# A change to a kernel

A Trainium2 kernel in raw Bass. Each change is traced through the code before it is run; then its result is given, and at the end why.

## The inputs

From the reference program:

~~~python
D_MODEL = 1024
BATCH = 1
SEQ = 512
DEPTH = 2
DEC_BATCH = 8
DEC_SEQ = 4
PAST_LEN = 1024
PAGE_SIZE = 128
W_CONV = D_MODEL // 4
W_POOL = D_MODEL // 4
W_ATTN = D_MODEL - W_CONV - W_POOL
N_HEADS = 8
HEAD_DIM = W_ATTN // N_HEADS
CONV_WIDTH = 3
POOL_WINDOWS = (2, 4, 8, 16)
POOL_GROUP = W_POOL // len(POOL_WINDOWS)
POOL_PREV = max(POOL_WINDOWS) - 1
IDX_HEADS = 8
IDX_DIM = 64
TOPK_MAX = 256
NUM_BUCKETS = 32
MAX_DISTANCE = 128
D_FF = ((8 * D_MODEL // 3 + 127) // 128) * 128
Q_BLOCK = 128
EPS = 1e-6
SPLITS = (W_CONV, W_CONV, W_CONV, W_POOL, W_ATTN, W_ATTN, W_ATTN, IDX_HEADS * IDX_DIM, IDX_DIM, IDX_HEADS)
D_IN = sum(SPLITS)
kernel_name = "hymba_conv_pool_dsa_macaron_step"
_drawn_inputs = setup_inputs
def setup_inputs(seed: int = 0) -> dict:
    key = jax.random.key(seed)
    ks = jax.random.split(key, 32)
    n_pages = PAST_LEN // PAGE_SIZE
    n_used = DEC_BATCH * n_pages
    n_phys = n_used + max(1, n_used // 4)
    f32 = jnp.float32
    def nrm(k, shape, scale=1.0):
        return jax.random.normal(k, shape, f32) * scale
    def gain(k, shape):
        return 1.0 + 0.01 * jax.random.normal(k, shape, f32)
    page_table = jax.random.permutation(ks[7], n_phys)[:n_used].reshape(DEC_BATCH, n_pages).astype(jnp.int32)
    return {
        'x_prompt': nrm(ks[0], (BATCH, SEQ, D_MODEL)),
        'x_sample': nrm(ks[1], (DEC_BATCH, DEC_SEQ, D_MODEL)),
        'cache_k': nrm(ks[2], (DEPTH, n_phys, PAGE_SIZE, N_HEADS, HEAD_DIM)),
        'cache_v': nrm(ks[3], (DEPTH, n_phys, PAGE_SIZE, N_HEADS, HEAD_DIM)),
        'cache_kidx': nrm(ks[4], (DEPTH, n_phys, PAGE_SIZE, IDX_DIM)),
        'state_conv': nrm(ks[5], (DEPTH, DEC_BATCH, CONV_WIDTH - 1, W_CONV)),
        'state_pool': nrm(ks[6], (DEPTH, DEC_BATCH, POOL_PREV, W_POOL)),
        'page_table': page_table,
        'norm_ffn1': gain(ks[8], (DEPTH, D_MODEL)),
        'ffn1_gate': nrm(ks[9], (DEPTH, D_MODEL, D_FF), D_MODEL ** -0.5),
        'ffn1_up': nrm(ks[10], (DEPTH, D_MODEL, D_FF), D_MODEL ** -0.5),
        'ffn1_down': nrm(ks[11], (DEPTH, D_FF, D_MODEL), D_FF ** -0.5),
        'norm_mix': gain(ks[12], (DEPTH, D_MODEL)),
        'w_in': nrm(ks[13], (DEPTH, D_MODEL, D_IN), D_MODEL ** -0.5),
        'conv_w': nrm(ks[14], (DEPTH, CONV_WIDTH, W_CONV), 0.5),
        'pool_w': nrm(ks[15], (DEPTH, len(POOL_WINDOWS), POOL_GROUP, POOL_GROUP), POOL_GROUP ** -0.5),
        'pool_scale': gain(ks[16], (DEPTH, W_POOL)),
        'w_o': nrm(ks[17], (DEPTH, D_MODEL, D_MODEL), D_MODEL ** -0.5),
        'norm_ffn2': gain(ks[18], (DEPTH, D_MODEL)),
        'ffn2_gate': nrm(ks[19], (DEPTH, D_MODEL, D_FF), D_MODEL ** -0.5),
        'ffn2_up': nrm(ks[20], (DEPTH, D_MODEL, D_FF), D_MODEL ** -0.5),
        'ffn2_down': nrm(ks[21], (DEPTH, D_FF, D_MODEL), D_FF ** -0.5),
        'rel_bias': nrm(ks[22], (NUM_BUCKETS, N_HEADS), 0.5),
        'norm_final': gain(ks[23], (D_MODEL,)),
    }
def setup_inputs(seed=0):
    import zlib
    import numpy as np
    out = dict(_drawn_inputs(seed))
    spreads = {}
    factors = {'norm_ffn1': 4.194,
     'norm_mix': 2.67,
     'pool_scale': 8.0,
     'norm_ffn2': 8.0,
     'norm_final': 5.796}
    for name, (base, spread) in spreads.items():
        noise = np.random.default_rng([zlib.crc32(name.encode()), seed]).standard_normal(out[name].shape)
        drawn = base * np.exp(spread * noise) if base else spread * noise
        out[name] = __import__('jax').numpy.asarray(drawn.astype(out[name].dtype))
    for name, factor in factors.items():
        out[name] = (out[name] * factor).astype(out[name].dtype)
    return out
~~~

## The kernel

This version passes the check below. Parts that the changes do not touch are left out, as marked.

~~~python
from contextlib import ExitStack
import numpy as np
import concourse.bass as bass
from concourse import mybir
F32 = mybir.dt.float32
F32R = mybir.dt.float32r
I32 = mybir.dt.int32
ACT = mybir.ActivationFunctionType
ALU = mybir.AluOpType
ds = bass.ds
P = 128
D, SEQ, DEPTH, DB, DT, PAST, PAGE = 1024, 512, 2, 8, 4, 1024, 128
DFF, NH, HD, IH, ID = 2816, 8, 64, 8, 64
WC, WP, WA = 256, 256, 512
# ... lines 15 to 25 left out
QB = SEQ // P
# ... lines 27 to 140 left out
S_IN = 2 + 5 * DEPTH
WT_OPS = 19
def trunk(nc, a):
    ctx = ExitStack()
    with ctx:
        sem_n = [0]
        def sem(name):
            sem_n[0] += 1
            return ctx.enter_context(nc.semaphore(name))
# ... lines 150 to 197 left out
        kn_stage = at("kn_stage", [P, 4, WA], r_whi)
        kn_last = at("kn_last", [DB * DT, WA], r_whi + 8192)
# ... lines 200 to 218 left out
        vn = at("vn", [P, 5, WA], r_vn)
# ... lines 220 to 227 left out
        vecs = at("vecs", [P, DEPTH * 32 + 8], region((DEPTH * 32 + 8) * 4))
# ... lines 229 to 234 left out
        cut = at("cut", [64, 4], region(32))
# ... lines 236 to 239 left out
        relx = at("relx", [32, DT, P], r_cz + 2048)
        epsb = at("epsb", [P, 1], region(32))
        pt_sb = at("pt_sb", [1, DB * NPG], region(DB * NPG * 4), I32)
        vrows = at("vrows", [P, P], r_cz + 4096)
        srow = at("srow", [P, 2, WC], r_vn + 4096)
        r_stage = r_cat + 4 * TOK * 4 + 4096
        tail_st = at("tail_st", [47, 2, P], r_stage + 1280)
        conv_st = at("conv_st", [6 * DB, 2, 2 * P], r_stage + 2304)
        ki_st = at("ki_st", [P, 5, ID], r_stage)
        cat_hi = lambda c: h_lo[:, c, :] if c < 4 else h_hi[:, c, :]
        cat_lo = lambda c: h_lo[:, c + 4, :] if c < 4 else h_hi[:, c - 4, :]
        C = lambda name, rows=P, n=None, off=0: cst[0:rows, CO[name] + off:CO[name] + off + (n or _CW[name])]
        ident = C('ident')
        halves = lambda ap: ap.rearrange("p (a b) -> p a b", a=2)
        WOFF = {1: 0, 2: 2 * P, 3: 5 * P}
        ps = ctx.enter_context(nc.psum_tensor("ps", [P, 8, 512], F32))
        pair = lambda p, rows=P, n=HT: ps[0:rows, 2 * p:2 * p + 2, 0:n]
        gain = lambda l, ph, c: vecs[:, l * 32 + 8 * ph + c:l * 32 + 8 * ph + c + 1]
        lvec = lambda l, off: vecs[:, l * 32 + off:l * 32 + off + 1]
        loaded = [sem(f"raw_loaded{r}") for r in range(RAW_SLOTS)]
        units_hi = sem("units_hi")
        units_split = sem("units_split")
        tiles = sem("tiles")
        x_updates = sem("x_updates")
        sq_done, ssum_done = sem("sq_done"), sem("ssum_done")
        sum_mm, root_done, rms_done = sem("square_sum_mm"), sem("rms_root_done"), sem("rms_done")
        final_mm, final_root, final_rms = sem("final_sum_mm"), sem("final_root_done"), sem("final_rms_done")
        gr_done, up_done = sem("gate_scaled_done"), sem("up_scaled_done")
        normed_done, hhi_done, h_ready = sem("normed_done"), sem("hhi_done"), sem("h_ready")
        gained = sem("gained")
        h_odd = sem("h_odd_ready")
        silu_done, gu_done = sem("silu_done"), sem("gu_done")
        acthi_done, act_ready = sem("acthi_done"), sem("act_ready")
        s_ident, s_cst = sem("identity_loaded"), sem("constants_loaded")
        s_in, s_rel, s_oh, s_scr = sem("start_loads"), sem("rel_bias_loaded"), sem("onehots_loaded"), sem("bias_scratch")
        s_xrow = [sem(f"xrow{t}") for t in range(5)]
        zeroed, relx_done, tp_done = sem("zeroed"), sem("relx_done"), sem("tp_done")
        vecs_done, st_loaded, pw_loaded, st_done = sem("vecs_done"), sem("st_loaded"), sem("pw_loaded"), sem("st_done")
        z_done, wt_done, relu_done, iacc_done = sem("z_done"), sem("wt_done"), sem("relu_done"), sem("iacc_done")
        kidx_loaded = sem("kidx_loaded")
        kit_done, score_mm, srelu_done, sc_done = sem("kit_done"), sem("score_mm"), sem("srelu_done"), sem("sc_done")
        topk, masks_done, swapped = sem("topk_steps"), sem("masks_done"), sem("best_swapped")
        pool_chain = sem("pool_chain")
        ucx_done, d_done, qz_done = sem("ucx_done"), sem("d_done"), sem("qz_done")
        tail_done, pm_done, kin_done = sem("tail_done"), sem("pm_done"), sem("kin_done")
        kn_done, vn_done = sem("k_natural_done"), sem("v_natural_done")
        k_loaded = [sem(f"k_loaded{n}") for n in range(4)]
        v_loaded = [sem(f"v_loaded{n}") for n in range(6)]
        ring_act, ring_dve = sem("ring_emptied_act"), sem("ring_emptied_dve")
        logit_mm = sem("logit_mm")
        slog_done, sexp_done, snorm_done = sem("slog_done"), sem("sexp_done"), sem("snorm_done")
        sout_mm = sem("sout_mm")
        own_done = sem("own_done")
        strip_loaded = sem("strip_loaded")
# ... lines 294 to 300 stand in the diff
        def hold(eng, who, s, v):
            eng.wait_ge(s, v)
            eng.sem_inc(passed[who], 1)
        def unit0(l, ph):
            return l * U_LAYER + (0, U_FFN, U_FFN + U_MIX)[ph]
        def tile0(l, ph):
            return l * T_LAYER + T_START + (0, T_FFN, T_FFN + T_MIX)[ph]
        def x0(l, ph):
            return l * X_LAYER + X_START + (0, 8 * FB, 8 * FB + 8, X_LAYER)[ph]
        def T(l, name):
            return tile0(l, 1) + MIX_NO[name] + 1
        def norm_no(l, ph):
            return l * 3 + ph
        def raw_loads(l, ph, i, c):
            twice = 16 if c % 3 < 2 else 0
            before = (0, U_FFN, U_FFN + U_MIX)[ph] // 3
            return l * (16 * (U_LAYER // 3) + twice) + 32 * i + 16 * (before + c // 3 + 1) + (twice if ph else 0)
        TAIL = SEQ - 15
        NEWROWS = DB * DT
        rows_of = lambda t: P if t < 4 else NEWROWS
        CONV_TAPS, POOL_SC = 24, 30
        block = ctx.enter_context(nc.Block())
        @block.sync
        def _(sp):
            def load(l, ph, i, c, dst, src):
                hold(sp, "sp", units_split, unit0(l, ph) + 6 * i + c + 1)
                sp.dma_start(dst, src).then_inc(loaded[c % 3], 16)
            def k_rows(c):
                return raw[:, c % 3, :].rearrange("p (k n) -> p k n", k=KC)
            def index_pages(l, b, pgs):
                for pg in pgs:
                    page = sp.value_load(pt_sb[0:1, ds(b * NPG + pg, 1)], min_val=0, max_val=last_page)
                    sp.dma_start(kipages[:, pg, ds(b, 1), :].rearrange("p o d -> p (o d)"), a['cache_kidx'][l, page, :, :]).then_inc(kidx_loaded, 16)
            def ffn(l, f):
                ph = 2 * f
                gate, up = (a[f'ffn{f + 1}_{n}'].rearrange("l (k p) f -> l p k f", p=P) for n in ('gate', 'up'))
                down = a[f'ffn{f + 1}_down']
                def gate_up(i, j, c0):
                    for n, w in enumerate((gate, gate, up, up)):
                        load(l, ph, j, c0 + n, k_rows(c0 + n), w[l, :, :, ds(i * 256 + P * (n % 2), P)])
                def down_rows(i, j, c0):
                    for m in range(2):
                        load(l, ph, j, c0 + m, raw[:, (c0 + m) % 3, :], down[l, ds(i * 256 + m * P, P), :])
                gate_up(0, 0, 0)
                if f == 0:
                    with sp.Fori(0, DB) as j:
                        gate_up(j + 1, j, 4)
                        hold(sp, "sp", tiles, tile0(l, 0) + 1)
                        index_pages(l, j, range(0, NPG // 2))
                        if l == 0:
                            hold(sp, "sp", tp_done, 3)
                            sp.dma_start(a['scratch'][:, ds(16 * j, 16), :], tp_sb[:, :].unsqueeze(1).to_broadcast([NH, 16, NTP])).then_inc(s_scr, 16)
                        down_rows(j, j, 8)
                        index_pages(l, j, range(NPG // 2, NPG))
                with sp.Fori(0 if f else DB, FB - 1) as j:
                    gate_up(j + 1, j, 4)
                    down_rows(j, j, 8)
                down_rows(FB - 1, 0, U_FFN - 2)
            def x_rows(t):
                src = (a['x_prompt'][0, t * P:(t + 1) * P, :] if t < 4
                       else a['x_sample'].rearrange("b t d -> (b t) d"))
                sp.dma_start(yst[0:rows_of(t), t, :], src).then_inc(s_xrow[t], 16)
            sp.dma_start(cst[:, 0:P], a['consts'][:, 0:P]).then_inc(s_ident, 16)
            for t in range(5):
                x_rows(t)
            w_in = a['w_in'].rearrange("l (k p) f -> l p k f", p=P)
            w_o = a['w_o'].rearrange("l (k p) f -> l p k f", p=P)
            ck, cv = (a[n].rearrange("l n p h d -> l n p (h d)") for n in ('cache_k', 'cache_v'))
            last_page = a['cache_k'].shape[1] - 1
            first_col = dict(QI=C_QI, CG=C_CG, XIN=C_XIN, BG=C_BG, U=C_U, Q=C_Q, K=C_K, V=C_V)
            page_no = {}
            def pages(l, u, dst, src, s, keep=False):
                for q in range(4):
                    at_ = (4 * (u // NPG) + q) * NPG + u % NPG
                    page = page_no.pop(at_, None)
                    if page is None:
                        page = sp.value_load(pt_sb[0:1, at_:at_ + 1], min_val=0, max_val=last_page)
                    if keep:
                        page_no[at_] = page
                    sp.dma_start(dst[:, q, :], src[l, page, :, :]).then_inc(s, 16)
            for l in range(DEPTH):
                ffn(l, 0)
                if l == 0:
# ... lines 384 to 389 stand in the diff
                    r = 64 * (g % 2)
                    sp.dma_start(pw[r:r + 64, g // 2, r:r + 64], a['pool_w'][l, g, :, :]).then_inc(pw_loaded, 16)
                for c in range(4):
                    k0, s = 4 * (c % 2), raw[:, c % 3, 0:512].rearrange("p (k n) -> p k n", k=4)
                    if c < 2:
                        load(l, 1, 0, c, s[:, :, 0:ID], w_in[l, :, k0:k0 + 4, C_KI:C_KI + ID])
                        sp.dma_start(s[:, :, ID:2 * ID], w_in[l, :, k0:k0 + 4, C_KI:C_KI + ID]).then_inc(loaded[c % 3], 16)
                    else:
                        load(l, 1, 0, c, s, w_in[l, :, k0:k0 + 4, D_IN - P:D_IN])
                def z_unit(n):
                    f0 = first_col[Z_TILES[n][:-1]] + P * int(Z_TILES[n][-1])
                    load(l, 1, 0, n + 2, k_rows(n + 2), w_in[l, :, :, f0:f0 + P])
                for n in range(2, 6):
                    z_unit(n)
                for n in range(6, 26):
                    z_unit(n)
                    if n == 24:
                        hold(sp, "sp", topk, l * TOPK_STEPS + 157)
                        for e in range(2):
                            sp.dma_start(best[32 * e:32 * e + 32, 1, :], best[32 - 32 * e:64 - 32 * e, 0, :]).then_inc(swapped, 16)
                def keys(u):
                    hold(sp, "sp", tiles, T(l, f'K{u - 4}_3' if u >= 4 else ('U1', 'V1', 'V3', 'V3')[u]))
                    pages(l, u, kp[KSLOT[u]], ck, k_loaded[KSLOT[u]], keep=u in KEPT)
                for u in range(4):
                    keys(u)
                hold(sp, "sp", s_scr, 16 * DB)
                src = bass.AP(a['scratch'].tensor, P - 1, [[NTP - 1, P], [P * NTP, NH], [1, 2 * P]])
                sp.dma_start(strip[:, :, :], src).then_inc(strip_loaded, 16)
                hold(sp, "sp", kin_done, l * 2 + 2)
                sp.dma_start(a['kidx_prompt'].rearrange("l b (t p) d -> l p (b t) d", p=P)[l, :, :, :], ki_st[:, 0:4, :]).then_inc(out_small, 16)
# ... lines 420 to 427 stand in the diff
                    elif VSLOT[v] >= 2:
                        hold(sp, "sp", tiles, T(l, f'K{LAST_KEYS_IN[VSLOT[v]]}_3'))
                    pages(l, v, vp[VSLOT[v]], cv, v_loaded[VSLOT[v]])
                for u in range(4, 16):
                    keys(u)
                    if u >= VFIRST:
                        vals(u - VFIRST)
                for v in range(5, 16):
                    vals(v)
                    if v == 11:
                        hold(sp, "sp", tiles, T(l, 'PN1'))
                        for n in range(3):
                            load(l, 1, 0, 28 + n, k_rows(28 + n), w_o[l, :, :, n * P:(n + 1) * P])
                for n in range(3, 8):
                    load(l, 1, 0, 28 + n, k_rows(28 + n), w_o[l, :, :, n * P:(n + 1) * P])
                ffn(l, 1)
            for t in range(5):
                sp.wait_ge(y_done[t], 1)
                dst = (a['y_prompt'][0, t * P:(t + 1) * P, :] if t < 4 else a['y_sample'].rearrange("b t d -> (b t) d"))
# ... lines 447 to 454 stand in the diff
        def _(act):
            def hi(l, ph, i, c, n=1024, slot_free=None):
                if slot_free is not None:
                    act.wait_ge(tiles, slot_free)
                act.wait_ge(loaded[c % 3], raw_loads(l, ph, i, c))
                act.activation(w_hi[:, c % 6, 0:n], raw[:, c % 3, 0:n], ACT.Copy).then_inc(units_hi, 1)
            def square(k, c):
                if c >= 3:
                    act.wait_ge(ssum_done, k * (KC - 1) + c - 2)
                slot = 1 + c % 2 if c else 0
                act.activation(sq[:, slot, :], xT[:, c, :], ACT.Square).then_inc(sq_done, 1)
            def split_x(l, ph, xready):
                k = norm_no(l, ph)
                for c in range(KC):
                    act.wait_ge(x_updates, xready - (KC - 1 - c))
                    act.activation(h_hi[:, c, :], xT[:, c, :], ACT.Copy, scale=gain(l, ph, c)).then_inc(hhi_done, 1)
                    if c % 2:
                        act.activation(normed[:, c // 2, :], xT[:, c, :], ACT.Copy, scale=gain(l, ph, c)).then_inc(gained, 1)
                    square(k, c)
            def squares(k, xready):
                for c in range(KC):
                    act.wait_ge(x_updates, xready - (KC - 1 - c))
                    square(k, c)
            def final_x(xready):
                for c in range(KC):
                    act.wait_ge(x_updates, xready - (KC - 1 - c))
                    act.activation(yT[:, c, :], xT[:, c, :], ACT.Copy, scale=gain(DEPTH, 0, c)).then_inc(hhi_done, 1)
                    square(3 * DEPTH, c)
            def root(k, p):
                act.wait_ge(sum_mm, k + 1)
                act.activation(halves(rms[:, :]), pair(p), ACT.Sqrt, scale=1.0 / D, bias=epsb[:, 0:1]).then_inc(root_done, 1)
            def split_h(l, ph):
                for c in range(KC):
                    act.wait_ge(normed_done, l * KC + c + 1)
                    act.activation(h_hi[:, c, :], normed[:, c % 4, :], ACT.Copy, scale=gain(l, ph, c)).then_inc(hhi_done, 1)
                    if c % 2:
                        act.activation(normed[:, c % 4, :], normed[:, c % 4, :], ACT.Copy, scale=gain(l, ph, c)).then_inc(gained, 1)
            def ffn(l, f):
                ph = 2 * f
                t0, s0 = tile0(l, ph), (l * 2 + f) * 2 * FB
                def silu_of(i, m):
                    act.wait_ge(gr_done, s0 + 2 * i + m + 1)
                    act.activation(silu[:, m, :], silu[:, m, :], ACT.Silu).then_inc(silu_done, 1)
                def act_high(i, buf):
                    for m in range(2):
                        act.wait_ge(gu_done, s0 + 2 * i + m + 1)
                        act.activation(act_hi[:, buf, m, :], gated[:, m, :], ACT.Copy).then_inc(acthi_done, 1)
                root(norm_no(l, ph), 3)
                hi(l, ph, 0, 3)
                silu_of(0, 0)
                silu_of(0, 1)
                hi(l, ph, 0, 4)
                hi(l, ph, 0, 5)
                act_high(0, 0)
                def step(j, buf):
                    for c in range(6, 12):
                        hi(l, ph, j, c, slot_free=t0 + 12 * j + (-5, -4, 4, 4, 5, 6)[c - 6])
                        if c < 8:
                            silu_of(j + 1, c - 6)
                    act_high(j + 1, buf)
                with act.Fori(0, (FB - 1) // 2) as jj:
                    step(2 * jj, 1)
                    step(2 * jj + 1, 0)
            act.dma_start(rel_sb[:, :], a['rel_bias']).then_inc(s_rel, 16)
            for l in range(DEPTH):
                for n, v in enumerate(('norm_ffn1', 'norm_mix', 'norm_ffn2')):
                    act.dma_start(vrows[l * 32 + 8 * n:l * 32 + 8 * n + 8, :],
                                  a[v][l, :].rearrange("(c p) -> c p", p=P)).then_inc(s_in, 16)
                act.dma_start(vrows[l * 32 + 24:l * 32 + 30, :],
                              a['conv_w'][l, :, :].rearrange("j (c p) -> (j c) p", p=P)).then_inc(s_in, 16)
                act.dma_start(vrows[l * 32 + 30:l * 32 + 32, :],
                              a['pool_scale'][l, :].rearrange("(c p) -> c p", p=P)).then_inc(s_in, 16)
            act.dma_start(vrows[DEPTH * 32:DEPTH * 32 + 8, :],
                          a['norm_final'].rearrange("(c p) -> c p", p=P)).then_inc(s_in, 16)
            act.dma_start(pt_sb[0:1, :], a['page_table'].rearrange("(o b) n -> o (b n)", o=1)).then_inc(s_in, 16)
            act.dma_start(oh[:, :], a['onehots']).then_inc(s_oh, 16)
            act.dma_start(cst[:, P:NCONST], a['consts'][:, P:NCONST]).then_inc(s_cst, 16)
            act.wait_ge(vecs_done, 1)
            act.wait_ge(x_updates, X_START)
            for c in range(KC):
                act.activation(h_hi[:, c, :], xT[:, c, :], ACT.Copy, scale=gain(0, 0, c)).then_inc(hhi_done, 1)
                if c in (1, 2):
                    hi(0, 0, 0, c - 1)
            hi(0, 0, 0, 2)
            act.wait_ge(tiles, 7)
            act.activation(far_sb[:, :], ps[0:NH, 4, 0:1], ACT.Copy, scale=-1.0).then_inc(tp_done, 1)
            act.wait_ge(tp_done, 2)
            act.activation(tp_sb[:, P - 1:NTP], ps[0:NH, 4, 0:NTN], ACT.Identity, bias=far_sb[:, 0:1]).then_inc(tp_done, 1)
            for c in range(KC):
                square(0, c)
            for l in range(DEPTH):
                ffn(l, 0)
                for c in range(3):
                    hi(l, 1, 0, c, 512, slot_free=tile0(l, 0) + 12 * (FB - 2) + (7, 8, 16)[c])
                squares(norm_no(l, 1), x0(l, 1))
                root(norm_no(l, 1), 2)
                def index_keys(r):
                    act.wait_ge(tiles, T(l, f'KIT{r}'))
# ... lines 553 to 558 stand in the diff
                index_keys(1)
                hi(l, 1, 0, 3, 512)
                split_h(l, 1)
                index_keys(2)
                index_keys(3)
                zdst = {'KI': ki[:, :], 'WI': wi[:, :]}
                zscale = {f'Q{c}': SCALE for c in range(4)}
                for c in range(4):
                    zdst |= {f'QI{c}': qi[:, c, :], f'Q{c}': qT[:, c, :], f'K{c}': kT[:, c, :], f'V{c}': v_sb[:, c, :]}
                for j in range(2):
                    zdst |= {n + str(j): cz[:, q, :] for q, n in enumerate(('CG', 'XIN', 'BG', 'U'))}
                def z(name):
                    act.wait_ge(tiles, T(l, name))
                    act.activation(halves(zdst[name]), pair(Z_PAIR[Z_NO[name]]), ACT.Copy, scale=zscale.get(name, 1.0)).then_inc(z_done, 1)
                def hi_m(c):
                    prev = c - 6
                    name = ('KI' if prev < 2 else Z_TILES[max(prev - 2, 1)] if prev < 28 else f'WO{prev - 28}')
                    hi(l, 1, 0, c, slot_free=T(l, name))
                def hi_o(c):
                    if c < 30:
                        act.wait_ge(sout_mm, l * 16 + 8)
                        hi(l, 1, 0, c)
                    elif c < 34:
                        act.wait_ge(sout_mm, l * 16 + (15, 16)[(c - 30) // 2])
                        hi(l, 1, 0, c)
                    else:
                        hi(l, 1, 0, c, slot_free=T(l, f'WO{c - 34}'))
                def z_with_hi(first, last, ahead=4):
                    for n in range(first, last):
                        if n + ahead < 6:
                            hi(l, 1, 0, n + ahead)
                        else:
                            hi_m(n + ahead)
                        z(Z_TILES[n])
                def prompt_relu(n):
                    L = (2 + n % 3) * P
                    act.wait_ge(tiles, T(l, f'IS{n}'))
                    if n >= 2:
                        act.wait_ge(iacc_done, l * 27 + 2 * (n - 1))
                    act.activation(prelu[:, n % 2, :, 0:L], pair(2 + n % 2, P, L), ACT.Relu, scale=ID ** -0.5).then_inc(relu_done, 1)
                def sample_relu(g):
                    act.wait_ge(score_mm, l * 2 + g + 1)
                    act.activation(srelu[:, g, :, :], ps[:, 0:3, 0:LT], ACT.Relu, scale=ID ** -0.5).then_inc(srelu_done, 1)
                z_with_hi(0, 4)
                for n in range(3):
                    prompt_relu(n)
                z_with_hi(4, 5)
                for n in range(3, 6):
                    prompt_relu(n)
                z_with_hi(5, 6)
                for n in range(6, 10):
                    prompt_relu(n)
                sample_relu(0)
# ... lines 612 to 616 left out
                for dst in (work_s, keep_s):
                    act.activation(dst[:, :].rearrange("p (a b) -> p a b", a=2), ps[0:64, 0:2, 0:LH // 2], ACT.Copy).then_inc(sc_done, 1)
# ... lines 619 to 641 left out
                for t in range(5):
                    act.wait_ge(tiles, T(l, f'NT{t}'))
                    act.activation(vn[0:rows_of(t), t, :], ps[0:rows_of(t), NT_BANK[t] + 1, :], ACT.Copy).then_inc(vn_done, 1)
                def from_ring(name, dst, n=512):
                    act.wait_ge(tiles, T(l, name))
                    act.activation(dst, ps[:, RING_BANKS[RING_NO[name] % NRB], 0:n], ACT.Copy).then_inc(ring_act, 1)
# ... lines 648 to 653 left out
                for s in range(STEPS):
                    t = TICK_AT.get(s, -1)
                    if s < KSTEPS:
                        for q in (0, 2, 3):
                            if q == 0 and s >= 2:
                                hold(act, "act", logit_mm, l * 16 + s - 1)
# ... lines 660 to 683 left out
                    if s in CAT_AT:
                        c = CAT_AT[s]
                        if c == 0:
                            hold(act, "act", logit_mm, (l + 1) * 16)
# ... lines 688 to 706 left out
                if l + 1 < DEPTH:
# ... lines 708 to 710 left out
            final_x(x0(DEPTH, 0))
# ... lines 712 to 715 left out
            for t in (0, 2, 4):
                act.wait_ge(tiles, T_START + DEPTH * T_LAYER + 1 + t)
                b0 = 2 * (t % 3)
                act.activation(yst[0:rows_of(t), t, :].rearrange("p (a b) -> p a b", a=2), ps[0:rows_of(t), b0:b0 + 2, :], ACT.Copy,
                               scale=rtok[0:rows_of(t), t:t + 1]).then_inc(y_done[t], 1)
        @block.gpsimd
        def _(pool):
# ... lines 723 to 744 left out
            for l in range(DEPTH):
# ... lines 746 to 789 left out
                    link(pool.memset(e[:, 0:15], 0.0))
                    link(pool.tensor_copy(ext_new[:, :, 0:15], new(states[:, j, 0:120], 15)))
                    link(pool.tensor_copy(e[:, 15:15 + SEQ], u[:, 0:SEQ]))
                    link(pool.tensor_copy(ext_new[:, :, 15:19], new(u[:, SEQ:TOK], DT)))
                    link(pool.tensor_tensor(s[:, 1:NPX], e[:, 1:NPX], e[:, 0:NPX - 1], ALU.add))
                def pool_diff(j):
                    u, (d, m, w) = cz[:, 3, :], pb
                    link(pool.tensor_scalar(m[:, 15:NPX], w[:, 15:NPX], cst[:, CO['rwin'] + j:CO['rwin'] + j + 1], None, ALU.mult))
                    link(pool.tensor_tensor(m[:, 15:31], w[:, 15:31], cst[:, CO['rcnt'] + 16 * j:CO['rcnt'] + 16 * j + 16], ALU.mult))
                    link(pool.tensor_tensor(d[:, 0:SEQ], m[:, 15:15 + SEQ], u[:, 0:SEQ], ALU.subtract))
                    pool.tensor_tensor(new(d[:, SEQ:TOK], DT), new(m[:, 15 + SEQ:NPX], 19)[:, :, 15:19], new(u[:, SEQ:TOK], DT), ALU.subtract).then_inc(d_done, 1)
                    hold(pool, "pool", d_done, l * 2 + j + 1)
                for c in range(14):
                    if c == 4:
                        low_odd(l, 1)
                    lo(l, 1, 0, c, 512 if c < 4 else 1024)
                conv_products(0)
                lo(l, 1, 0, 14)
                conv_sum(0, 0)
                lo(l, 1, 0, 15)
                conv_sum(0, 1)
                lo(l, 1, 0, 16)
                windows(0, 0)
                lo(l, 1, 0, 17)
                hold(pool, "pool", units_split, unit0(l, 1) + 18 + RAW_SLOTS)
                windows(0, 1)
                lo(l, 1, 0, 18)
                pool_diff(0)
                lo(l, 1, 0, 19)
                for c in range(20, 28):
                    lo(l, 1, 0, c)
                hold(pool, "pool", units_split, unit0(l, 1) + 28 + RAW_SLOTS)
                conv_products(1)
                hold(pool, "pool", z_done, l * 26 + 14)
                hold(pool, "pool", tiles, T(l, 'KIN'))
                link(pool.memset(qz[:, :, :, :], 0.0))
                for h in range(NH):
                    r = 64 * (h % 2)
                    ins = pool.tensor_copy(qz[r:r + 64, h // 2, :, DT * h:DT * (h + 1)], new(qT[r:r + 64, h // 2, SEQ:TOK], DT))
                    ins.then_inc(qz_done, 1)
                hold(pool, "pool", qz_done, (l + 1) * NH)
                hold(pool, "pool", tiles, T(l, 'PM0'))
                for part in range(2):
                    conv_sum(1, part)
                for part in range(2):
                    windows(1, part)
                pool_diff(1)
                hold(pool, "pool", tail_done, l * 6 + 6)
                pool.dma_start(a['pool_prompt'].rearrange("l b t (j c) -> l (b t) j c", c=P)[l, :, :, :], tail_st[0:15, :, :]).then_inc(out_tail, 16)
                for t in range(DT):
                    pool.dma_start(a['pool_sample'].rearrange("l b t (j c) -> l b t j c", c=P)[l, :, 11 + t, :, :],
                                 tail_st[15 + t:15 + t + 4 * DB - 3:4, :, :]).then_inc(out_tail, 16)
                for t in range(2):
# ... lines 843 to 857 stand in the diff
                ffn(l, 2)
        @block.vector
        def _(dve):
            def add_square(k, c):
                dve.wait_ge(sq_done, k * KC + c + 1)
                if c > 1:
                    dve.wait_ge(ssum_done, k * (KC - 1) + c - 1)
                dve.tensor_tensor(sq[:, 0, :], sq[:, 0, :], sq[:, 1 + c % 2, :], ALU.add).then_inc(ssum_done, 1)
            def recip(k):
                dve.wait_ge(root_done, k + 1)
                dve.reciprocal(rms[:, :], rms[:, :]).then_inc(rms_done, 1)
            def norm(l):
                k = norm_no(l, 1)
                recip(k)
                dve.wait_ge(rms_done, k + 1)
                for c in range(KC):
                    if c >= 4:
                        dve.wait_ge(h_odd if c % 2 else h_ready, k * (KC // 2) + c // 2 - 1)
                    dve.tensor_tensor(normed[:, c % 4, :], xT[:, c, :], rms[:, :], ALU.mult).then_inc(normed_done, 1)
                    if c % 2:
                        dve.wait_ge(hhi_done, k * KC + c)
                        dve.scalar_tensor_tensor(h_lo[:, c - 1, :], normed[:, (c - 1) % 4, :], gain(l, 1, c - 1), h_hi[:, c - 1, :].bitcast(F32),
                                                 ALU.mult, ALU.subtract).then_inc(h_ready, 1)
            def low_x(l, ph, c):
                dve.wait_ge(hhi_done, norm_no(l, ph) * KC + c + 1)
                dve.scalar_tensor_tensor(h_lo[:, c, :], xT[:, c, :], gain(l, ph, c), h_hi[:, c, :].bitcast(F32),
                                         ALU.mult, ALU.subtract).then_inc(h_ready, 1)
            def ffn(l, f):
                ph = 2 * f
                t0, s0, xb = tile0(l, ph), (l * 2 + f) * 2 * FB, x0(l, ph)
                nxt = (l, 1) if f == 0 else (l + 1, 0)
                recip(norm_no(l, ph))
                dve.wait_ge(rms_done, norm_no(l, ph) + 1)
                def gate_up(i, tile, again=True):
                    def up(m):
                        if again:
                            dve.wait_ge(act_ready, s0 + 2 * i + m - 1)
                        dve.wait_ge(tiles, tile + 2 + m)
                        dve.tensor_tensor(halves(gated[:, m, :]), pair(2 + m), halves(rms[:, :]), ALU.mult).then_inc(up_done, 1)
                        dve.wait_ge(silu_done, s0 + 2 * i + m + 1)
                        dve.wait_ge(up_done, s0 + 2 * i + m + 1)
                        dve.tensor_tensor(gated[:, m, :], gated[:, m, :], silu[:, m, :], ALU.mult).then_inc(gu_done, 1)
                    for m in range(2):
                        if again:
                            dve.wait_ge(gu_done, s0 + 2 * i + m - 1)
                        dve.wait_ge(tiles, tile + m)
                        dve.tensor_tensor(halves(silu[:, m, :]), pair(m), halves(rms[:, :]), ALU.mult).then_inc(gr_done, 1)
                    up(0)
                    up(1)
                def act_low(i, buf):
                    for m in range(2):
                        dve.wait_ge(acthi_done, s0 + 2 * i + m + 1)
                        dve.tensor_tensor(act_lo[:, buf, m, :], gated[:, m, :], act_hi[:, buf, m, :].bitcast(F32), ALU.subtract).then_inc(act_ready, 1)
# ... lines 911 to 924 left out
                for c in range(KC):
                    add_chunk(FB - 1, t0 + T_FFN - 7, c)
                    if nxt[1] == 0 and nxt[0] < DEPTH and c % 2:
# ... lines 928 to 939 left out
            for t in range(5):
                dve.wait_ge(tiles, t + 1 + t // 4)
                r = rows_of(t)
                if t == 4:
                    dve.tensor_copy(vecs[:, :], ps[:, 2, 0:DEPTH * 32 + 8]).then_inc(vecs_done, 1)
# ... lines 945 to 958 left out
            for l in range(DEPTH):
# ... lines 960 to 1002 left out
                for dst in (work_s, keep_s):
                    dve.memset(dst[0:32, PAST // 2:LH], TAKEN).then_inc(masks_done, 1)
                    new = dst[32:64, PAST // 2:LH]
# ... lines 1006 to 1015 left out
                rows = [work_p[:, WOFF[qb]:WOFF[qb] + (qb + 1) * P] for qb in range(1, QB)]
                for r in range(TOPK_P // 8):
                    at0 = l * TOPK_STEPS + 10 * r
                    first, second = best[:, 0, 16 * r:16 * r + 8], best[:, 0, 16 * r + 8:16 * r + 16]
                    largest(top8[:, 0, :], rows[0], at0 - 4)
                    largest(first, work_s[:, :], at0 - 1)
                    largest(top8[:, 1, :], rows[1], at0 - 2)
                    strike(work_s[:, :], first, at0 + 2)
                    largest(top8[:, 2, :], rows[2], at0)
                    strike(rows[0], top8[:, 0, :], at0 + 1)
                    largest(second, work_s[:, :], at0 + 4)
                    strike(rows[1], top8[:, 1, :], at0 + 3)
                    strike(work_s[:, :], second, at0 + 7)
                    strike(rows[2], top8[:, 2, :], at0 + 5)
# ... lines 1030 to 1057 left out
                for t in range(5):
                    dve.wait_ge(tiles, T(l, f'NT{t}'))
                    dve.tensor_copy(kn_stage[:, t, :] if t < 4 else kn_last[:, :], ps[0:rows_of(t), NT_BANK[t], :]).then_inc(kn_done, 1)
                def from_ring(name, dst, n=512, rows=P):
                    dve.wait_ge(tiles, T(l, name))
                    dve.tensor_copy(dst, ps[0:rows, RING_BANKS[RING_NO[name] % NRB], 0:n]).then_inc(ring_dve, 1)
                def s_half(g, hf):
                    hold(dve, "dve", logit_mm, l * 16 + 8 * g + 4 * hf + 4)
# ... lines 1066 to 1125 left out
                for s in range(STEPS):
# ... lines 1127 to 1131 left out
                    if s < KSTEPS:
                        if s >= 2:
                            dve.wait_ge(logit_mm, l * 16 + s - 1)
# ... lines 1135 to 1174 left out
            for t in (1, 3):
                dve.wait_ge(tiles, T_START + DEPTH * T_LAYER + 1 + t)
# ... lines 1177 to 1179 left out
        def _(pe):
# ... lines 1181 to 1254 left out
            for t in range(5):
                r = rows_of(t)
                if t == 4:
                    pe.wait_ge(s_in, 16 * S_IN)
                    pe.wait_ge(x_updates, 2)
                    nv = DEPTH * 32 + 8
# ... lines 1261 to 1274 left out
            for l in range(DEPTH):
# ... lines 1276 to 1398 left out
                for t in range(5):
                    r = rows_of(t)
# ... lines 1401 to 1415 left out
                for t in range(5):
                    r, bank = rows_of(t), NT_BANK[t]
                    if t == 3:
                        hold(pe, "pe", tail_done, l * 6 + 6)
                    if t == 4:
                        hold(pe, "pe", kn_done, l * 5 + 2)
                        hold(pe, "pe", vn_done, l * 5 + 2)
# ... lines 1423 to 1426 left out
                def ring_bank(name):
                    no = RING_NO[name]
                    if no < NRB:
                        hold(pe, "pe", (kn_done, kn_done, vn_done)[no], l * 5 + (3, 1, 1)[no])
# ... lines 1431 to 1442 left out
                def sample_logits(u):
                    g, pg = u // NPG, u % NPG
                    if u == 0:
                        hold(pe, "pe", qz_done, (l + 1) * NH)
                        hold(pe, "pe", masks_done, (l + 1) * MASK_OPS)
                        hold(pe, "pe", vn_done, l * 5 + 5)
# ... lines 1449 to 1460 left out
                    ins.then_inc(logit_mm, 1)
# ... lines 1462 to 1480 left out
                def values(v):
# ... lines 1482 to 1494 left out
                    if pg == NPG - 1:
                        for q in range(4):
                            mine = slice(32 * q, 32 * q + 32)
                            ins = pe.matmul(ps[mine, 2, :], pTn[g][:, mine], vn[0:NEWROWS, 4, :], start=False, stop=True)
# ... lines 1499 to 1522 left out
                def prompt_values(m):
# ... lines 1524 to 1527 left out
                    for e in range(2):
                        h = 2 * (m % 4) + e
                        for kb in range(QB_OF(m) + 1):
                            ins = pe.matmul(ps[64 * e:64 * e + 64, 7, 0:P], vn[:, kb, HD * h:HD * (h + 1)], pTp[:, e, P * kb:P * (kb + 1)],
                                            start=kb == 0, stop=kb == QB_OF(m))
                    ins.then_inc(tiles, 1)
                for s in range(STEPS):
# ... lines 1535 to 1541 left out
                    if s == 1:
                        hold(pe, "pe", kn_done, l * 5 + 4)
                        hold(pe, "pe", vn_done, l * 5 + 4)
# ... lines 1545 to 1579 left out
            def final_turn(t):
                r = rows_of(t)
                if t >= 3:
                    pe.wait_ge(y_done[t - 3], 1)
                else:
                    pe.wait_ge(x_updates, x0(DEPTH, 0) - 3 + t)
                for c in range(KC):
                    pe.wait_ge(hhi_done, 3 * DEPTH * KC + c + 1)
# ... lines 1588 to 1591 left out
            pe.wait_ge(ssum_done, (3 * DEPTH + 1) * (KC - 1))
            for t in range(5):
                ins = pe.matmul(ps[0:rows_of(t), 6, t:t + 1], sq[:, 0, P * t:P * t + rows_of(t)], ones[:, 0:1], start=True, stop=True)
# ... lines 1595 to 1600 left out
_OUTS = [('y_prompt', (1, SEQ, D)), ('y_sample', (DB, DT, D)),
         ('k_prompt', (DEPTH, 1, SEQ, NH, HD)), ('v_prompt', (DEPTH, 1, SEQ, NH, HD)), ('kidx_prompt', (DEPTH, 1, SEQ, ID)),
         ('conv_prompt', (DEPTH, 1, 2, WC)), ('pool_prompt', (DEPTH, 1, 15, WP)),
         ('k_sample', (DEPTH, DB, DT, NH, HD)), ('v_sample', (DEPTH, DB, DT, NH, HD)), ('kidx_sample', (DEPTH, DB, DT, ID)),
         ('conv_sample', (DEPTH, DB, 2, WC)), ('pool_sample', (DEPTH, DB, 15, WP))]
def kernel(**inputs):
# ... lines 1607 to 1616 left out
    for name, shape in _OUTS:
        aps[name] = nc.dram_tensor(f"out_{name}", shape, F32, kind="ExternalOutput").ap()
# ... lines 1619 to 1621 left out
    return tuple(r.results[0][f"out_{name}"] for name, _ in _OUTS)
~~~

## The check

Each version is built for the chip and then run in the instruction-level simulator with its race detector on. The run must end, and the outputs must be finite and agree with the reference within bounds. A version can fail by a data race, a semaphore race, a deadlock, NaN or inf, wrong values, a read of memory that it has not written, or a refusal by the build. The simulator fills memory that was never written with NaN and refuses most reads of bytes that still belong to an earlier tile. The race detector takes semaphore waits and drains, with what follows from them, as order. Queue order serves between TensorE's matmuls and transposes, except in the row-tile case below; on another engine it does not order a compute instruction's write after an earlier compute instruction's read, whatever the distance. It also counts as data races, when nothing orders them, two engines on one PSUM bank and 32-partition quadrant, reads included; two matmuls from different row tiles of one tiling mode into one bank and quadrant; and two Pool instructions in which different Q7 cores both read or both write the same 16 partitions, the cores being counted from each operand's start partition. A wait on an engine's compute instruction covers its earlier compute instructions. Most reads of SBUF or PSUM bytes last written under another tensor's name are refused, padding included.

## Change 1, to the kernel above

~~~diff
--- before.py
+++ after.py
@@ -294,7 +294,7 @@
         plog_done, pexp_done, pnorm_done = sem("plog_done"), sem("pexp_done"), sem("pnorm_done")
         po_done = sem("po_done")
         cathi_done, cat_ready = sem("cathi_done"), sem("cat_ready")
-        out_nat = [sem("out_nat0"), sem("out_nat1")]
+        out_k, out_v = ([sem(f"out_{n}{i}") for i in range(2)] for n in "kv")
         out_small, out_tail, y_done = sem("out_small"), sem("out_tail"), [sem(f"y_done{t}") for t in range(5)]
         s_y = [sem("out_y0"), sem("out_y1")]
         passed = {n: sem(f"passed_{n}") for n in ("sp", "act", "pool", "dve", "pe")}
@@ -384,6 +384,9 @@
                     sp.dma_start(a['pool_sample'].rearrange("l b t c -> (l b) t c")[:, 0:11, :],
                                  a['state_pool'].rearrange("l b t c -> (l b) t c")[:, DT:15, :]).then_inc(out_small, 16)
                 hold(sp, "sp", tiles, tile0(l, 0) + 1)
+                if l:
+                    hold(sp, "sp", out_v[0], l * 48)
+                    hold(sp, "sp", out_v[1], l * 32)
                 sp.dma_start(srow[0:DB * 15, 0, :], a['state_pool'].rearrange("l b t c -> l (b t) c")[l, :, :]).then_inc(st_loaded, 16)
                 sp.dma_start(srow[0:DB * 2, 1, :], a['state_conv'].rearrange("l b t c -> l (b t) c")[l, :, :]).then_inc(st_loaded, 16)
                 for g in range(4):
@@ -420,8 +423,8 @@
                 sp.dma_start(a['kidx_sample'].rearrange("l b t d -> l (b t) d")[l, :, :], ki_st[0:NEWROWS, 4, :]).then_inc(out_small, 16)
                 def vals(v):
                     if v == 0:
-                        hold(sp, "sp", out_nat[0], (l + 1) * 96)
-                        hold(sp, "sp", out_nat[1], (l + 1) * 64)
+                        hold(sp, "sp", out_k[0], (l + 1) * 48)
+                        hold(sp, "sp", out_k[1], (l + 1) * 32)
                     prev = [w for w in range(v) if VSLOT[w] == VSLOT[v]]
                     if prev:
                         hold(sp, "sp", sout_mm, l * 16 + prev[-1] + 1)
@@ -447,8 +450,9 @@
                 sp.dma_start(dst, yst[0:rows_of(t), t, :]).then_inc(s_y[t % 2], 16)
             sp.wait_ge(s_y[0], 48)
             sp.wait_ge(s_y[1], 32)
-            sp.wait_ge(out_nat[0], DEPTH * 96)
-            sp.wait_ge(out_nat[1], DEPTH * 64)
+            for out in (out_k, out_v):
+                sp.wait_ge(out[0], DEPTH * 48)
+                sp.wait_ge(out[1], DEPTH * 32)
             sp.wait_ge(out_small, 16 + DEPTH * 16 * OUT_SMALL)
             sp.wait_ge(out_tail, DEPTH * 16 * OUT_TAIL)
         @block.scalar
@@ -553,6 +557,9 @@
                     if r == 3:
                         act.wait_ge(s_scr, 16 * DB)
                     act.activation(kidxT[r][:, 0:PAST].rearrange("p (a b) -> p a b", a=2), pair(r % 2, P, 512), ACT.Copy).then_inc(kit_done, 1)
+                if l:
+                    hold(act, "act", out_v[0], l * 48)
+                    hold(act, "act", out_v[1], l * 32)
                 act.wait_ge(tiles, T(l, 'ST'))
                 act.activation(states[:, :, :], ps[:, 6:8, 0:136], ACT.Copy).then_inc(st_done, 1)
                 index_keys(0)
@@ -843,15 +850,17 @@
                     pool.dma_start(a['conv_sample'].rearrange("l b t (j c) -> l b t j c", c=P)[l, :, t, :, :],
                                  conv_st[4 + t:4 + t + 6 * DB - 5:6, :, 0:P]).then_inc(out_tail, 16)
                 pool.dma_start(a['conv_prompt'].rearrange("l b t (j c) -> l (b t) j c", c=P)[l, :, :, :], conv_st[0:2, :, P:2 * P]).then_inc(out_tail, 16)
-                def natural_rows(t):
+                def natural_rows(name, t, rows, out):
+                    dst = (a[name + '_prompt'].rearrange("l b s h d -> l (b s) (h d)")[l, t * P:(t + 1) * P, :] if t < 4
+                           else a[name + '_sample'].rearrange("l b s h d -> l (b s) (h d)")[l, :, :])
+                    pool.dma_start(dst, rows).then_inc(out[t % 2], 16)
+                for t in range(5):
                     hold(pool, "pool", kn_done, l * 5 + t + 1)
-                    hold(pool, "pool", vn_done, l * 5 + t + 1)
-                    for n, rows in (('k', kn_stage[:, t, :] if t < 4 else kn_last[:, :]), ('v', vn[0:rows_of(t), t, :])):
-                        dst = (a[n + '_prompt'].rearrange("l b s h d -> l (b s) (h d)")[l, t * P:(t + 1) * P, :] if t < 4
-                               else a[n + '_sample'].rearrange("l b s h d -> l (b s) (h d)")[l, :, :])
-                        pool.dma_start(dst, rows).then_inc(out_nat[t % 2], 16)
+                    natural_rows('k', t, kn_stage[:, t, :] if t < 4 else kn_last[:, :], out_k)
+                hold(pool, "pool", vn_done, l * 5 + 5)
+                hold(pool, "pool", logit_mm, (l + 1) * 16)
                 for t in range(5):
-                    natural_rows(t)
+                    natural_rows('v', t, vn[0:rows_of(t), t, :], out_v)
                 for c in range(28, 36):
                     lo(l, 1, 0, c)
                 assert steps[0] == POOL_CHAIN, steps
~~~

### Trace

1. Hunks in order.
   - Semaphores: `out_nat` (2) becomes `out_k` and `out_v` (2 each).
   - SP, before the `srow` loads: for l=1 it holds on `out_v[0]` at 48 and `out_v[1]` at 32.
   - SP, `vals(0)`: it holds on `out_k` at (l+1)*48 and (l+1)*32, where it held on `out_nat` at 96 and 64.
   - SP tail: it waits for both pairs at DEPTH*48 and DEPTH*32.
   - ACT, before the `states` copy: the same two `out_v` holds for l=1.
   - Pool: the five key rows go out first, each behind `kn_done`. Then come holds on `vn_done` and on `logit_mm` at (l+1)*16, then the five value rows, then `lo(28..35)`.

2. Counts. `natural_rows` increments `out[t % 2]` by 16. For t=0,2,4 that is 48 on index 0, and for t=1,3 it is 32 on index 1, per layer and per name. `vals(0)` asks 48/32 at l=0 and 96/64 at l=1. The l=1 guards ask 48/32, the whole of layer 0. The tail asks 96/64. Every total matches all increments issued so far, so partial completions of several DMAs cannot stand in for a missing one.

3. Can layer 1 increments reach a layer 0 wait? Layer 1's `out_v` DMAs stand behind `logit_mm` at 32. That needs layer 1 key pages, which SP issues after its own `out_v` holds. It also needs sample queries, which ACT writes with `z` after its hold ahead of `states`. Likewise layer 1's key DMAs follow `kn_done` of layer 1, and SP reaches layer 1's weight loads only after `vals(0)` of layer 0. The waits are ordered before the later increments.

4. Does the new Pool hold make a cycle? The sixteenth logit needs all sixteen key units. SP issues `keys(0..3)`, then `keys(4..15)` with `vals(u - VFIRST)` between. `vals(0)` waits for `out_k`. Pool issues those five DMAs before `hold(pool, "pool", logit_mm, (l + 1) * 16)`, needing only `kn_done`. So SP's wait does not pass through the new hold.

5. What does Pool now delay? It delays `lo(28)` onward, and with it `units_split`. `load` waits for `unit0 + c + 1`, and Pool's own `unit0(l, 1) + 28 + RAW_SLOTS` marks 28 units split. So load 28 needs unit 25 split, load 30 needs unit 27, and load 31 needs unit 28. Loads 28 to 30 sit at `v == 11` and need only units Pool has finished. Load 31 comes after `vals(15)`, so all key and value pages are already issued. No key load stands behind a unit that Pool withholds.

6. Could ACT be stuck ahead of work for the logits? `hi_o(28)` and `hi_o(29)` wait for `sout_mm` at l*16+8 and for raw loads that do not depend on `lo(28)`. `hi_o(31)` does depend on unit 28 being split through its load, but it waits first for `sout_mm` at l*16+15. That is a value product of the second group, whose softmax needs logits 9 to 16. The sixteenth logit therefore precedes that point. Most of the step loops is left out, but the printed dependencies lead from logits to Pool, not back.

7. Does an early key DMA read unfinished rows? Row t waits for `kn_done` at l*5+t+1, and DVE produces row t as that increment: `dve.tensor_copy(kn_stage[:, t, :] if t < 4 else kn_last[:, :], ...)`. The dropped `vn_done` wait did not guard those bytes. For the values, `vn_done` at l*5+5 covers all five ACT copies, and t=4 reads only 32 rows, exactly what was written.

8. Key staging reuse: `kn_stage` lies at `r_whi`, 4*512*4 = 8192 bytes, and `kn_last` begins at 8192. At 4096 bytes a slot these cover `w_hi` slots 0 to 2. The first w_o unit to land there is unit 30 (30 % 6 = 0), behind `sout_mm` 15. Value products follow page loads issued after SP saw `out_k` full. So the narrower wait in `vals(0)` still covers the `kn_stage` readers.

9. Value rows: is `vn` written while a DMA still reads it? PE reads `vn`, and read beside read is harmless. `srow` is at `r_vn + 4096`, 2048 bytes, which is the t=2 row. It is rewritten by SP DMA in layer 1, and the two new holds stand just before. The next `vn` copies are by ACT, behind its new holds. The Trainium skill's DMA page says a dependent DMA needs the earlier one's full completion semaphore, and both writers wait for all of it.

10. Is there another tenant of `r_vn`? The old `vals(0)` wait ordered every later writer behind the value output; now only SP's and ACT's l=1 guards do. A writer there in `ffn(l, 1)`, in layer 1's first FFN or in the final `yst` stage would be unordered. The printed allocations name only `vn` and `srow` in that region. Lines 200 to 234 are partly left out, so `states` and others cannot be placed. DVE and Pool work fed by `st_done` or `z_done` follows ACT's guard anyway. No printed line shows an unguarded writer.

11. Other legality. Two extra semaphores are small against the 256 on the core, of which some are reserved. The value DMAs keep their SBUF source and DRAM destination, issued from Pool as before. `hold` adds no `link`, so `assert steps[0] == POOL_CHAIN` is unaffected. All printed uses of `out_nat` are replaced; a use in an omitted line would stop the build, and none is shown. At the end SP waits for every `out_v`, so the outputs have landed.

12. Weighing. The counts agree, the new Pool hold depends only on work that needs none of its successors, and both next-layer writers are guarded. The riskiest access is the late value DMA from `vn`, closed by `hold(sp, "sp", out_v[0], l * 48)` with its partner and by the same pair on ACT. The remaining doubt is an unseen tenant of `r_vn`, which would be a data race. The forecast is a pass.

Verdict before the run: it passes the check (chance of passing: 77 in 100).

### Result

The version passed the check.

## Why change 1 passed

A near version failed with a data race:

~~~text
RaceCondition: Single-core race (core 0)
WRITE(srow_138) without proper synchronization with prior op READ(vn_110) that updates out_v0 to 32, but this WRITE only waited on out_v0 >= 0. Both are SDMA packets (numbered per (queue, engine) ring, over the whole run, in the order their producers registered them): prior is packets on SWDGE queue 0 (qPoolDynamic) engines 0,1,2,3,4,5,6,7,8,9,10,11,12,13,14,15 (#15 on engine 0); current is packets on HWDGE queue of SP (qSPDynamicHW) engines 0,1,2,3,4,5,6,7,8,9,10,11,12,13,14 (#518 on engine 0): different DMA queues, and nothing but a waited semaphore orders packets across queues. Remedy: wait [cut]
[cut]
~~~

From that version to this one:

~~~diff
--- before.py
+++ after.py
@@ -385,4 +385,7 @@
                                  a['state_pool'].rearrange("l b t c -> (l b) t c")[:, DT:15, :]).then_inc(out_small, 16)
                 hold(sp, "sp", tiles, tile0(l, 0) + 1)
+                if l:
+                    hold(sp, "sp", out_v[0], l * 48)
+                    hold(sp, "sp", out_v[1], l * 32)
                 sp.dma_start(srow[0:DB * 15, 0, :], a['state_pool'].rearrange("l b t c -> l (b t) c")[l, :, :]).then_inc(st_loaded, 16)
                 sp.dma_start(srow[0:DB * 2, 1, :], a['state_conv'].rearrange("l b t c -> l (b t) c")[l, :, :]).then_inc(st_loaded, 16)
@@ -555,4 +558,7 @@
                         act.wait_ge(s_scr, 16 * DB)
                     act.activation(kidxT[r][:, 0:PAST].rearrange("p (a b) -> p a b", a=2), pair(r % 2, P, 512), ACT.Copy).then_inc(kit_done, 1)
+                if l:
+                    hold(act, "act", out_v[0], l * 48)
+                    hold(act, "act", out_v[1], l * 32)
                 act.wait_ge(tiles, T(l, 'ST'))
                 act.activation(states[:, :, :], ps[:, 6:8, 0:136], ACT.Copy).then_inc(st_done, 1)
~~~

The value rows now leave late: Pool issues them only after `hold(pool, "pool", logit_mm, (l + 1) * 16)`, and `vals(0)` waits for `out_k` alone. SP therefore no longer gets an order after the value output from that wait.

The danger is the shared region. `srow` sits at `r_vn + 4096` and takes 2*256*4 = 2048 bytes, exactly row t=2 of `vn`, whose rows are 512*4 = 2048 bytes. In layer 1 SP loads `srow` by DMA over bytes that a value DMA of layer 0 reads. `hold(sp, "sp", out_v[0], l * 48)`, placed just before that load, asks for 48, which is t=0, 2 and 4 complete.

The near version lacks the holds. Its message names WRITE(srow) against the READ(vn) that brings `out_v0` to 32, the second increment, so t=2, and says that the write had waited on `out_v0 >= 0`. The rule, from the message and the Trainium skill's DMA page, is that the queues themselves do not order DMAs on different queues; waiting for the earlier one's full completion semaphore before issuing the later one does.

The ACT pair precedes the later `vn` copies. No run removes it alone, so its separate need is not run. The new Pool hold closes no cycle: the key DMAs that `vals(0)` awaits are issued before it.

On a chip. No chip run of this version is shown, and a pass in the simulator leaves that open.

The trace in hindsight. Step 9 decided it: it placed `srow` on the t=2 row and named the two holds before its load, the very pair of accesses in the near version's message. The counts recompute: 48 and 32 per layer for each name, 96 and 64 at the end; load 31 needs unit 28; unit 30 takes `w_hi` slot 0.

Step 10's doubt about another tenant of `r_vn` rested on left-out lines; the pass settles it for the simulator, with no race reported. Step 6 relied on unprinted step loops for its order of logits before value products; the run ended without deadlock, which agrees.

To carry over. When a wait is split so that one group of DMAs completes later, list every tensor allocated over that group's source region and check that each next writer waits for the full completion count of the late group, or follows an engine that has waited for it.
